# A change to a kernel

A Trainium2 kernel in raw Bass. Each change is traced through the code before it is run; then its result is given, and at the end why.

## The inputs

From the reference program:

~~~python
D_MODEL = 1024
BATCH = 1
SEQ = 256
DEPTH = 2
EPS = 1e-6
SB_HEADS = 8
SB_HEAD_DIM = D_MODEL // 16
SB_WIDTH = SB_HEADS * SB_HEAD_DIM
SB_BLOCK = 128
GLA_HEADS = 4
GLA_DV = D_MODEL // 8
GLA_DK = GLA_DV // 2
GLA_KW = GLA_HEADS * GLA_DK
GLA_VW = GLA_HEADS * GLA_DV
GLA_GATE_RANK = 16
GLA_GATE_NORM = 16.0
GLA_CHUNK = 64
AB_SPLITS = [SB_WIDTH, 2 * SB_WIDTH, 3 * SB_WIDTH,
             3 * SB_WIDTH + GLA_KW, 3 * SB_WIDTH + 2 * GLA_KW,
             3 * SB_WIDTH + 2 * GLA_KW + GLA_VW,
             3 * SB_WIDTH + 2 * GLA_KW + 2 * GLA_VW]
AB_IN = 3 * SB_WIDTH + 2 * GLA_KW + 2 * GLA_VW + GLA_GATE_RANK
AB_MIX = SB_WIDTH + GLA_VW
SGU_WIDTH = 2 * D_MODEL
SGU_GROUPS = 8
SGU_GROUP_DIM = SGU_WIDTH // SGU_GROUPS
SGU_CHUNK = 128
PEER_HEADS = 8
PEER_TOPK = 16
N_KEYS = 128
N_EXPERTS = N_KEYS * N_KEYS
PEER_QDIM = 256
PEER_QHALF = PEER_QDIM // 2
PEER_TOKEN_BLOCK = 128
kernel_name = "hybrid_sb_gla_sgu_peer"
_drawn_inputs = setup_inputs
def setup_inputs(seed: int = 0) -> dict:
    key = jax.random.key(seed)
    ks = jax.random.split(key, 20)
    n_even = (DEPTH + 1) // 2
    n_odd = DEPTH // 2
    nrm = jax.random.normal
    f32 = jnp.float32
    return {
        "x": nrm(ks[0], (BATCH, SEQ, D_MODEL), f32),
        "norm_mix": 1.0 + 0.02 * nrm(ks[1], (DEPTH, D_MODEL), f32),
        "norm_ffn": 1.0 + 0.02 * nrm(ks[2], (DEPTH, D_MODEL), f32),
        "ab_w_in": nrm(ks[3], (n_even, D_MODEL, AB_IN), f32) * D_MODEL ** -0.5,
        "ab_w_alpha2": nrm(ks[4], (n_even, GLA_GATE_RANK, GLA_KW), f32) * GLA_GATE_RANK ** -0.5,
        "ab_b_alpha2": 0.1 * nrm(ks[5], (n_even, GLA_KW), f32),
        "ab_gla_norm": 1.0 + 0.02 * nrm(ks[6], (n_even, GLA_VW), f32),
        "ab_w_out": nrm(ks[7], (n_even, AB_MIX, D_MODEL), f32) * AB_MIX ** -0.5,
        "c_w_in": nrm(ks[8], (n_odd, D_MODEL, 2 * SGU_WIDTH), f32) * D_MODEL ** -0.5,
        "c_v_norm": 1.0 + 0.02 * nrm(ks[9], (n_odd, SGU_WIDTH), f32),
        "c_w_spatial": nrm(ks[10], (n_odd, SGU_GROUPS, SGU_CHUNK, SGU_CHUNK), f32) * SGU_CHUNK ** -0.5,
        "c_b_spatial": 1.0 + 0.02 * nrm(ks[11], (n_odd, SGU_GROUPS, SGU_CHUNK), f32),
        "c_w_out": nrm(ks[12], (n_odd, SGU_WIDTH, D_MODEL), f32) * SGU_WIDTH ** -0.5,
        "peer_w_q": nrm(ks[13], (DEPTH, D_MODEL, PEER_HEADS * PEER_QDIM), f32) * D_MODEL ** -0.5,
        "peer_subkeys": nrm(ks[14], (DEPTH, PEER_HEADS, 2, N_KEYS, PEER_QHALF), f32) * PEER_QHALF ** -0.5,
        "peer_u": nrm(ks[15], (DEPTH, N_EXPERTS, D_MODEL), f32) * D_MODEL ** -0.5,
        "peer_v": nrm(ks[16], (DEPTH, N_EXPERTS, D_MODEL), f32) * PEER_HEADS ** -0.5,
        "final_norm": 1.0 + 0.02 * nrm(ks[17], (D_MODEL,), f32),
    }
def setup_inputs(seed=0):
    import zlib
    import numpy as np
    out = dict(_drawn_inputs(seed))
    spreads = {}
    factors = {}
    for name, (base, spread) in spreads.items():
        noise = np.random.default_rng([zlib.crc32(name.encode()), seed]).standard_normal(out[name].shape)
        drawn = base * np.exp(spread * noise) if base else spread * noise
        out[name] = __import__('jax').numpy.asarray(drawn.astype(out[name].dtype))
    for name, factor in factors.items():
        out[name] = (out[name] * factor).astype(out[name].dtype)
    return out
~~~

## The kernel

This version passes the check below. Parts that the changes do not touch are left out, as marked.

~~~python
import concourse.bass as bass
from concourse import mybir
from collections import namedtuple
from contextlib import ExitStack
P = 128
NBLK = 2
T = P * NBLK
D = 1024
KT = D // P
CH = 512
EPS = 1e-6
SBH, SBD = 8, 64
GH, GDK, GDV, GC = 4, 64, 128, 64
RANK = 16
GATE_NORM = 16.0
SGW, SGG, SGC = 2048, 8, 256
PH, TOPK, NK = 8, 16, 128
NE = PH * TOPK
NEG = -1.0e30
LOWEST = -3.0e38
SLOTS = 8
STEPS = NE
PARTS = 4
PHEADS = PH // PARTS
PQ = 2 * PHEADS
WB = 4
BATCHES = 6
N_CONSTS = 2
N_MASKS = 14
IDENT_MASKS = 2
MIX_COLS, GLA_COLS, ALPHA_COLS, BIAS_COLS = 0, 2 * KT, 2 * KT + GH, 2 * KT + GH + 2
GAIN_COLS = BIAS_COLS + SGG
VNORM_COLS = GAIN_COLS + 3 * KT
N_COLS = VNORM_COLS + SGW // P
LAST_COL = 11
VNORM_COL = 14
def banks_of(kind, args):
    return {"TRANSPOSE": lambda: 2 * len(args[0]), "PROJQK": lambda: 4, "PROJV": lambda: 1,
            "RANK": lambda: 1, "ALPHA": lambda: 1, "GQ": lambda: 1, "GK": lambda: 1, "GG": lambda: 1, "GV": lambda: 1,
            "KD": lambda: 2, "GS": lambda: NBLK, "KV": lambda: 2 if args[0] == 0 else 1, "SOUT": lambda: 1,
            "GLAREAD": lambda: 1, "GLAT": lambda: 1,
            "VEC": lambda: 2, "VVEC": lambda: 2,
            "QPROD": lambda: 1, "QDOT": lambda: 1,
            "ZPROJ": lambda: 1, "MIXG": lambda: 1, "MIXT": lambda: 1, "MIXO": lambda: 1,
            }.get(kind, lambda: 0)()
TAKES = {"HTAKE": "TRANSPOSE", "STAKE": "SOUT", "GLATAKE": "GLAT", "QTAKE": "QPROD", "DTAKE": "QDOT", "QMORE": "QPROD", "ZMORE": "ZPROJ", "OMORE": "MIXO",
         "ZTAKE": "ZPROJ", "GTAKE": "MIXG", "TTAKE": "MIXT", "OTAKE": "MIXO"}
PIECES_OF = {"QMORE": 4, "ZMORE": 2, "OMORE": 2}
def first_chunk_holds(layer, m):
    return layer == 0 and m == 0
def chunks_of(kind, args):
    if kind == "QPROD":
        layer, b, m, heads = args
        return int(layer == 1 or (b == 0 and not first_chunk_holds(layer, m)))
    if kind in ("GG", "GV"):
        return int(kind == "GG" and args[0] == 0)
    return {"PROJQK": 2, "GQ": 1, "WOUT": 2, "ZPROJ": 1, "MIXO": 2}.get(kind, 0)
def in_batch(i):
    if i < 2:
        return [(hd, 0, 0) for hd in range(4 * i, 4 * i + 4)]
    return [(hd, kb, 1) for hd in (2 * i - 4, 2 * i - 3) for kb in range(NBLK)]
STICK_BANK = (0, 1, 2, 3, 0, 1)
GAINS = ("ffn0", "ffn1", "final")
ALL = tuple(range(PHEADS))
TILES = 2 * PHEADS
Z_PIECES = 4
O_PIECES = 8
Z_ORDER = ((4, 5, 6, 7, 0, 1, 2, 3), (3, 2, 4, 5, 6, 7, 0, 1))
LOW_ROOMS = ((0, 1), (2, 3))
SCORES_ROOM, Z_HIGH_ROOM, Z_LOW_ROOM = 4, 5, 6
MORE_ROOMS = (7, 8)
N_ROOMS = 9
TK_PARTS = 6
def gather_with(layer, b, *schedules):
    behind = {}
    for step, stage in (entry for schedule in schedules for entry in schedule):
        behind.setdefault(step, []).append(stage)
    out, at = [("ACC", layer, b)], 0
    for step in range(STEPS):
        if step in behind or step + 1 == STEPS:
            out.append(("GATHER", layer, b, at, step + 1))
            out += behind.get(step, [])
            at = step + 1
    return out
def transposed(norm, *blocks):
    return [("TRANSPOSE", blocks, norm), ("HTAKE", blocks, norm)]
def scored(layer, b, m, heads):
    q = (layer, b, m, heads)
    return [("QPROD", *q)] + [("QMORE", *q, i) for i in range(1, 2 * len(heads))] + [("QTAKE", *q), ("QDOT", *q)]
def projected(at, layer, b, m, gap=2):
    q = (layer, b, m, ALL)
    steps = [int(at + gap * i) for i in range(TILES)]
    done = steps[-1] + 1
    return ([(steps[0], ("QPROD", *q))] + [(steps[i], ("QMORE", *q, i)) for i in range(1, TILES)]
            + [(done, ("QTAKE", *q)), (done + 1, ("QDOT", *q)), (done + 3, ("DTAKE", *q))])
def ranked_now(layer, b, hd):
    out = [("TOPK", layer, b, hd, part) for part in range(TK_PARTS)]
    return out[:4] + [("GEXP", layer, b, hd)] + out[4:]
def ranked(at, layer, b, hd, gap=1):
    out = [(at + gap * part, ("TOPK", layer, b, hd, part)) for part in range(TK_PARTS)]
    return out[:4] + [(at + gap * 4, ("GEXP", layer, b, hd))] + out[4:]
def normed(at, name, b):
    vec = [(at + 1, ("VEC", name, b))] if name in GAINS else []
    return [(at, ("NORM", name, (b,)))] + vec + [(at + 1, ("NMEAN", name, b)), (at + 2, ("NSCALE", name, b))]
def normed_now(name, *blocks):
    return [("NORM", name, blocks)] + [(part, name, b) for b in blocks for part in ("NMEAN", "NSCALE")]
def mixed(at, b, k):
    return [(at, ("MIXG", b, k)), (at + 2, ("GTAKE", b, k)), (at + 3, ("MIXT", b, k)), (at + 5, ("TTAKE", b, k))]
def trunk_for(b, gap, order, between={}):
    out = [(0, ("QKEYS", 1))] if b == 0 else []
    out += [(1, ("ADD", 0, b))] + normed(2, "mix1", b) + [(5, ("TRANSPOSE", (b,), "mix1")), (6, ("HTAKE", (b,), "mix1"))]
    at = 7
    for j in order:
        steps = [int(at + gap * q) for q in range(Z_PIECES)]
        out += [(steps[0], ("ZPROJ", b, j))] + [(steps[q], ("ZMORE", b, j, q)) for q in range(1, Z_PIECES)]
        end = steps[-1]
        at += gap * Z_PIECES
        out += [(end + 1, ("ZTAKE", b, j))]
        if j == 7:
            out += [(end + 2, ("VNORM", b)), (int(at), ("VVEC", b, 0)), (end + 4, ("VMEAN", b)), (end + 5, ("VSCALE", b, 0))]
        elif j < 4:
            if j == 0:
                out += [(int(at), ("VVEC", b, 1)), (int(at) + 1, ("VSCALE", b, 1))]
            if order[0] == 4:
                out += mixed(end, b, j)
            elif j == 0:
                for i, k in enumerate((2, 3, 0)):
                    out += mixed(int(at) + 2 + 2 * i, b, k)
            elif j == 1:
                out += mixed(end + 1, b, j)
        if j in between:
            out += projected(at, 1, *between[j], gap)
            at += gap * TILES
    for n in range(2):
        steps = [int(at + gap * q) for q in range(O_PIECES)]
        out += [(steps[0], ("MIXO", b, n))] + [(steps[q], ("OMORE", b, n, q)) for q in range(1, O_PIECES)]
        at += gap * O_PIECES
        out += [(steps[-1] + 2, ("OTAKE", b, n))]
    at = steps[-1] + 2
    out += normed(at + 1, "ffn1", b) + [(at + 4, ("TRANSPOSE", (b,), "ffn1")), (at + 5, ("HTAKE", (b,), "ffn1"))]
    return sorted(out + projected(at + 5, 1, b, 0, 1.5) + ranked(at + 14, 1, b, 0), key=lambda entry: entry[0])
def ranks_for(b):
    return (ranked(0, 1, b, 1) + projected(1, 1, b, 1, 1.5) + ranked(12, 1, b, 2, 2) + ranked(25, 1, b, 3, 2)
            + ranked(39, 1, b, 4, 2) + ranked(52, 1, b, 5, 2) + ranked(68, 1, b, 6, 2) + ranked(83, 1, b, 7, 2))
def parts_for(b):
    return ranks_for(b) + projected(25, 1, b, 2) + projected(53, 1, b, 3)
def parts_of_layer0():
    out = [(0, ("SOUT", 1)), (1, ("STAKE", 1)), (1, ("GLASTAT", 1)), (2, ("GLAMEAN", 1)), (3, ("GLAOUT", 1)),
           (4, ("GLAT", 1)), (5, ("GLATAKE", 1)), (6, ("SPATIAL",)), (20, ("CAUSAL",))]
    out += [(step, ("OUT", 1, n, q)) for n, steps in enumerate(((2, 3, 6, 7), (4, 5, 8, 9))) for q, step in enumerate(steps)]
    out += ranked(0, 0, 0, 1) + [(10, ("OADD", 1))] + normed(11, "ffn0", 1)
    out += [(15, ("TRANSPOSE", (1,), "ffn0")), (16, ("HTAKE", (1,), "ffn0"))]
    return (out + projected(12, 0, 0, 1, 1) + ranked(20, 0, 0, 2) + ranked(26, 0, 0, 3)
            + projected(27, 0, 0, 2) + ranked(38, 0, 0, 4, 2) + projected(38, 0, 1, 1, 5) + ranked(50, 0, 0, 5, 2)
            + projected(56, 0, 1, 2, 3) + projected(68, 0, 0, 3, 1.5) + ranked(77, 0, 0, 6) + projected(76, 0, 1, 0, 4)
            + ranked(85, 0, 0, 7, 2) + projected(91, 0, 1, 3, 4) + ranked(97, 0, 1, 0, 2) + ranked(108, 0, 1, 1, 2)
            + ranked(120, 0, 1, 2))
def rest_of_layer0():
    return (ranked(2, 0, 1, 3, 2) + ranked(14, 0, 1, 4, 2) + ranked(26, 0, 1, 5, 2) + ranked(37, 0, 1, 6, 2)
            + ranked(48, 0, 1, 7, 2))
PLAN = ([("COLS",)] + normed_now("mix0", 0) + normed_now("mix0", 1) + transposed("mix0", 0, 1)
        + [("PROJQK",), ("STICKZ", 0), ("STICKZ", 1), ("SOFT", 0), ("SOFTLN", 0), ("LOG", 0), ("SOFT", 1), ("SOFTLN", 1),
           ("LOG", 1), ("PROJV", 0), ("RANK",), ("STICKE", 0), ("ALPHA",), ("STICKE", 1), ("GQ",), ("GK",),
           ("GG", 0), ("KD",), ("GG", 1), ("GS",), ("GV", 0), ("QKEYS", 0), ("WOUT",), ("SOUT", 0), ("STAKE", 0), ("KV", 0),
           ("OUT", 0, 0, 0), ("OUT", 0, 0, 1), ("GLAREAD", 0), ("OUT", 0, 1, 0), ("OUT", 0, 1, 1),
           ("GLASTAT", 0), ("GLAMEAN", 0), ("GLAOUT", 0), ("GLAT", 0), ("GLATAKE", 0), ("OUT", 0, 0, 2), ("OUT", 0, 0, 3), ("OUT", 0, 1, 2), ("OUT", 0, 1, 3),
           ("VEC", "ffn0", 0), ("STICKZ", 2), ("STICKZ", 3), ("OADD", 0), *normed_now("ffn0", 0),
           ("TRANSPOSE", (0,), "ffn0"), ("HTAKE", (0,), "ffn0")]
        + scored(0, 0, 0, (0,)) + [("DTAKE", 0, 0, 0, (0,)), ("STICKZ", 4), ("STICKZ", 5), ("SOFT", 2, 3, 4, 5)]
        + ranked_now(0, 0, 0)
        + [("SOFTLN", 2, 3, 4, 5), ("GV", 1), ("PROJV", 1), ("LOG", 2, 3, 4, 5)] + scored(0, 0, 0, (1,))[:-1]
        + [("STICKE", 2), ("STICKE", 3), ("KV", 1), ("QDOT", 0, 0, 0, (1,)), ("DTAKE", 0, 0, 0, (1,)),
           ("STICKE", 4), ("STICKE", 5), ("GLAREAD", 1)]
        + gather_with(0, 0, parts_of_layer0())
        + gather_with(0, 1, trunk_for(0, 1.9, Z_ORDER[0]), rest_of_layer0())
        + gather_with(1, 0, ranks_for(0), trunk_for(1, 1.6, Z_ORDER[1], {4: (0, 2), 0: (0, 3)}))
        + gather_with(1, 1, [(1, ("ADD", 1, 0))], parts_for(1), normed(14, "final", 0) + [(16, ("STORE", 0))])
        + [("FINISH",)])
IDS_ORDER = {stage[1:]: k for k, stage in enumerate(s for s in PLAN if s[0] == "GEXP")}
Place = namedtuple("Place", "bank chunk x_writes banks")
def walk():
    bank = chunk = x_writes = 0
    banks, chunks = {}, {}
    for kind, *args in PLAN:
        first = (TAKES[kind], *args[:PIECES_OF.get(kind, len(args))]) if kind in TAKES else (kind, *args)
        banks[kind, *args] = banks[first] if kind in TAKES else bank
        if first == (kind, *args):
            shared = kind == "QPROD" and args[0] == 0 and args[1] == 1 and args[2] > 0
            chunks[first] = chunks["QPROD", 0, 0, *args[2:]] if shared else chunk
        yield kind, args, Place(banks[kind, *args], chunks.get(first, chunk), x_writes, banks)
        bank += banks_of(kind, args)
        chunk += chunks_of(kind, args)
        x_writes += kind in ("ADD", "OADD") or (kind == "OTAKE" and args[1] == 1)
def half_uses(kind, args, places):
    if kind == "ZPROJ":
        return (places["ZMORE", *args, 1], places["ZMORE", *args, 3])
    if kind == "MIXO":
        return tuple(places["OMORE", *args, q] for q in (1, 3, 5, 7))
    if kind == "QPROD":
        last = (0, 1, *args[2:]) if args[0] == 0 else args
        done = places["QMORE", *last, TILES - 1] if len(args[3]) == PHEADS else places["QTAKE", *args]
        return (done, done)
    return None
def weight_rooms():
    places = {stage: at for at, stage in enumerate(PLAN)}
    last_mix = [max(places["MIXT", b, k] for k in range(4)) for b in range(NBLK)]
    spans = {SCORES_ROOM: [(places["TOPK", 0, 1, PH - 1, TK_PARTS - 1], places["VEC", "final", 0])]}
# ... lines 208 to 217 left out
    for kind, args, at in walk():
        for i in range(chunks_of(kind, args)):
# ... lines 220 to 222 left out
            for half in range(2):
                if uses is None:
                    room, wait = 2 * (n % 2) + half, "used"
                    used_until[room] = places["OUT", 1, i, 3] if kind == "WOUT" else places[name]
                elif name in kept and half in kept_halves[kept[name]]:
                    room, wait = homes[kept[name]][half], None
# ... lines 229 to 235 left out
                    choice = []
                    for r in range(N_ROOMS):
                        free_from, ok = used_until[r], r < SCORES_ROOM
                        for a, z in spans.get(r, ()):
                            if a < begin and until < z:
                                free_from, ok = max(free_from, a), True
                        if ok and free_from < begin and r not in pinned:
                            choice.append((free_from, r))
                    forced = name == ("ZPROJ", 0, 2) and half == 0
                    free_from, room = max(choice, key=lambda c: c[1]) if forced else min(choice)
                    wait = "used" if used_until[room] == free_from else "span"
                    used_until[room] = end
                if wait:
                    fills[room] += 1
                place.append(room)
                number.append(fills[room])
                new.append(wait)
                if half in kept_halves.get(name, ()):
                    pinned.add(room)
            rooms.append(place)
            numbers.append(number)
            fresh.append(new)
            homes[name] = place
    return rooms, numbers, fresh
ROOMS, FILLS, LOADS = weight_rooms()
HALVES = {}
for _stage in PLAN:
    if (_stage[0] == "ZMORE" and _stage[3] == 1) or (_stage[0] == "OMORE" and _stage[3] in (1, 3, 5)):
        HALVES[_stage] = len(HALVES) + 1
BANKS = {}
QUERIES = {}
for _kind, _args, _at in walk():
    BANKS[_kind, *_args] = _at.bank
    if _kind == "QPROD":
        QUERIES[*_args,] = len(QUERIES) % 3
def trunk(nc, x_in, cols, ab_w_in, ab_w_rank, ab_w_alpha2, ab_w_out, c_w_in, c_spatial, c_w_out,
          peer_w_q, peer_keys, peer_uv, out):
    f32, i32, u32 = mybir.dt.float32, mybir.dt.int32, mybir.dt.uint32
    ALU = mybir.AluOpType
    ACT = mybir.ActivationFunctionType
    AX = mybir.AxisListType
    ctx = ExitStack()
    with ctx:
        def sb(name, shape, dt=f32):
            return ctx.enter_context(nc.sbuf_tensor(name, shape, dt))
        def sem(name):
            return ctx.enter_context(nc.semaphore(name))
        x = sb("x", [P, NBLK, D])
        h = sb("h", [P, NBLK, D])
        hT = sb("hT", [P, KT, T])
        mixT = sb("mixT", [P, KT, T])
        weights = sb("weights", [P, 2, KT, CH])
        more = sb("more", [P, 2, KT // 2, CH])
        ring = sb("ring", [P, SLOTS, 2 * D])
        z = sb("z", [P, 2 * SGW])
        scores = sb("scores", [P, 2 * PH * NK])
        scores1 = sb("scores1", [P, 2 * PH * NK])
        stick_masks = sb("stick_masks", [P, 4, P])
        last_decay = sb("last_decay", [P, 2])
        consts = sb("consts", [P, N_COLS])
        keysT = sb("keysT", [P, 2 * PH, NK])
        spatialT = sb("spatialT", [P, SGG, P])
        queries = sb("queries", [P, 3, CH])
        diag = sb("diag", [P, SLOTS, P])
        ident = sb("ident", [P, P])
        digits = sb("digits", [P, TOPK])
        w_alpha = sb("w_alpha", [RANK, GH * GDK])
# ... lines 303 to 321 left out
        acc = [ctx.enter_context(nc.psum_tensor(f"acc{k}", [P, CH], f32)) for k in range(4)]
        work = [ctx.enter_context(nc.psum_tensor(f"work{k}", [P, CH], f32)) for k in range(WB)]
        def slots(k, n=1):
            return ring[:, :, :].rearrange("p a b -> p (a b)")[:, k * D:(k + n) * D]
# ... lines 326 to 331 left out
        before = stick_masks[:, 2, :]
# ... lines 333 to 406 left out
        def await_bank(eng, n):
            eng.wait_ge(full[n % WB], n // WB + 1)
            return work[n % WB]
        def claim_bank(eng, n):
            if n >= WB:
                eng.wait_ge(free[n % WB], n // WB)
            return work[n % WB]
        def await_chunk(eng, n, halves=(0, 1)):
            for half in halves:
                eng.wait_ge(chunk_in[ROOMS[n][half]], 16 * FILLS[n][half])
            return [wide_rooms[ROOMS[n][k // 4]][:, k % 4, :] for k in range(KT)]
        def first_step(layer, b):
            return (2 * layer + b) * STEPS
        def score_rows(layer, b, hd, n=1):
            if (layer, b, hd) == (0, 0, 0):
                return first_scores
            rows = scores1 if (layer, b) == (0, 1) else scores
            return rows[:, 2 * hd * NK:2 * (hd + n) * NK]
        def head_of(tile, b, hd):
            return tile[:, b, hd * TOPK:(hd + 1) * TOPK]
        def halves(bank, n=2):
            return bank[:, :].rearrange("p (j t) -> p j t", j=n)
# ... lines 429 to 431 left out
        def _(sp):
            norms = 0
            room_used = {}
            def filled(n):
                return full[n % WB], n // WB + 1
# ... lines 437 to 450 left out
            for kind, args, at in walk():
# ... lines 452 to 458 left out
                elif kind == "PROJQK":
                    for j in range(2):
                        load_chunk(chunk + j, ab_w_in[j], 2 * [filled(bank + 2 * j + 1)])
                    sp.dma_start(w_rank[:, :, :], ab_w_rank).then_inc(consts_in, 16)
                elif kind == "PROJV" and args[0] == 0:
                    for half in range(2):
                        sp.dma_start(v_chunk[half], ab_w_in[2][:, 4 * half:4 * half + 4, :]).then_inc(v_chunk_in[half], 16)
# ... lines 466 to 469 left out
                elif kind == "GG" and args[0] == 0:
                    load_chunk(chunk, ab_w_in[5], 2 * [filled(BANKS["GG", 1])])
                elif kind == "WOUT":
                    for n in range(2):
                        load_chunk(chunk + n, ab_w_out[n], 2 * [(out_full, 3 + n)])
# ... lines 475 to 482 left out
                elif kind == "QKEYS":
                    if args[0]:
                        sp.wait_ge(*filled(BANKS["QDOT", 0, 1, 3, ALL]))
                    else:
                        sp.wait_ge(act_out, 2)
# ... lines 488 to 509 left out
        def _(pool):
            made = [0]
            def after(ins):
                made[0] += 1
                ins.then_inc(masks, 1)
# ... lines 515 to 537 left out
            for kind, args, at in walk():
# ... lines 539 to 551 left out
                elif kind == "GATHER":
                    layer, b, i0, i1 = args
                    for step in range(i0, i1):
                        t = first_step(layer, b) + step
                        pool.wait_ge(experts_ready, 1 + IDS_ORDER[layer, b, step // TOPK])
                        if t == 2:
                            n = BANKS["GV", 1]
                            pool.wait_ge(full[n % WB], n // WB + 1)
                        elif t == 4:
# ... lines 561 to 568 left out
                        pool.indirect_dma_start(
                            ring[:, t % SLOTS, :], None, uv_rows,
                            bass.IndirectOffsetOnAxis(ap=experts[:, b, step:step + 1], axis=0))\
                            .then_inc(row_in[t % SLOTS], 16)
        @block.scalar
        def _(act):
            links = [0]
            seen = {"dve": 0, "norm": 0, "root": 0}
            def link(ins):
                links[0] += 1
                ins.then_inc(act_link, 1)
                act.wait_ge(act_link, links[0])
            def await_dve():
                seen["dve"] += 1
                act.wait_ge(dve_out, seen["dve"])
            def norm(b, x_writes):
                k = seen["norm"]
                seen["norm"] += 1
                if k < NBLK:
                    act.wait_ge(x_in_sem[b], 16)
                else:
                    act.wait_ge(x_ready, x_writes)
                nc.scalar.activation(h[:, b, :], x[:, b, :], ACT.Square,
                                     accum_out=squares[:, k:k + 1]).then_inc(sq_ready, 1)
            def norm_root():
                k = seen["root"]
                seen["root"] += 1
                act.wait_ge(mean_ready, k + 1)
                nc.scalar.activation(roots[:, 1, k:k + 1], roots[:, 0, k:k + 1], ACT.Sqrt).then_inc(root_ready, 1)
            def take_hT(n, b):
                for half in range(2):
                    w = await_bank(act, n + half)
                    nc.scalar.activation(hT[:, half * 4:half * 4 + 4, b * P:(b + 1) * P], halves(w, 4), ACT.Copy)\
                        .then_inc(free[(n + half) % WB], 1)
            act.dma_start(w_alpha[:, :], ab_w_alpha2).then_inc(consts_in, 16)
            def stick_soft(batches):
                for i in batches:
                    act.wait_ge(scores_full, i + 1)
                    last = nc.scalar.activation(stick[i], acc[STICK_BANK[i]][:, :], ACT.Abs)
                link(last)
                for i in batches:
                    last = nc.scalar.activation(stick[i], stick[i], ACT.Exp, scale=-1.0)
                link(last)
            def stick_ln(batches):
                for i in batches:
                    nc.scalar.activation(stick[i], stick[i], ACT.Ln, bias=1.0).then_inc(soft_ready, 1)
            def stick_prob(i):
                act.wait_ge(exp_ready, i + 1)
                w = acc[STICK_BANK[i]]
                if i < 2:
                    dst = prob0[:, 4 * i:4 * i + 4, :].rearrange("p j t -> p (j t)")
                else:
                    dst = prob1[:, 2 * i - 4:2 * i - 2].rearrange("p j k t -> p (j k t)")
                nc.scalar.activation(dst, w[:, :], ACT.Exp).then_inc(prob_ready, 1)
            for kind, args, at in walk():
# ... lines 624 to 725 left out
                elif kind == "GATHER":
                    layer, b, i0, i1 = args
                    for step in range(i0, i1):
                        k = (first_step(layer, b) + step) % SLOTS
                        act.wait_ge(dots_done, first_step(layer, b) + step + 1)
                        link(nc.scalar.activation(gelus[:, k:k + 1], dots[:, k:k + 1], ACT.Gelu))
                        link(nc.scalar.activation(gelus[:, k:k + 1], gelus[:, k:k + 1], ACT.Copy,
# ... lines 733 to 771 left out
        def _(dve):
# ... lines 773 to 775 left out
            def link(ins):
                links[0] += 1
                ins.then_inc(dve_link, 1)
                dve.wait_ge(dve_link, links[0])
            def await_act():
                seen["act"] += 1
                dve.wait_ge(act_out, seen["act"])
            def norm_mean():
                k = seen["norm"]
                seen["norm"] += 1
                dve.wait_ge(sq_ready, k + 1)
                nc.vector.tensor_scalar(roots[:, 0, k:k + 1], squares[:, k:k + 1], 1.0 / D, EPS, ALU.mult, ALU.add)\
                    .then_inc(mean_ready, 1)
# ... lines 789 to 811 left out
            def take_keys(n0):
                dve.wait_ge(masks, N_MASKS)
                w = halves(await_bank(dve, n0))
                for j in range(2):
                    for r in range(2):
                        rows = slice(64 * r, 64 * r + 64)
                        last = nc.vector.tensor_copy(kz[rows, 2 * j + r, :], w[rows, j, :])
                last.then_inc(free[n0 % WB], 1)
            q_raw, k_raw = scT[:, 0].rearrange("p j t -> p (j t)"), scT[:, 1].rearrange("p j t -> p (j t)")
            def gla_decay():
                await_act()
                link(nc.vector.scalar_tensor_tensor(la, za, 0.0, t1, ALU.min, ALU.subtract))
                for j in range(2):
                    last = nc.vector.tensor_tensor_scan(bc[:, j * T:(j + 1) * T], resets[:, :], la[:, j * T:(j + 1) * T],
                                                        0.0, ALU.mult, ALU.add)
                link(last)
                shape = [P, 2 * T // GC, GC]
                bcc = bc.rearrange("p (c t) -> p c t", t=GC)
                nc.vector.tensor_tensor(t1.rearrange("p (c t) -> p c t", t=GC), bcc[:, :, GC - 1:GC].to_broadcast(shape),
                                        bcc, ALU.subtract).then_inc(dve_out, 1)
            def gla_take(n, dst):
                w = await_bank(dve, n)
                link(nc.vector.tensor_copy(dst, w[:, :]))
                dve.sem_inc(free[n % WB], 1)
            def gla_silu(n, b):
                await_act()
                link(nc.vector.tensor_tensor(gg[b], gg[b], work[n % WB][:, :], ALU.mult))
                dve.sem_inc(free[n % WB], 1)
# ... lines 840 to 870 left out
            def gla_mean(b):
                await_act()
                nc.vector.tensor_scalar(gla_stat[:, b, 1, :], gla_stat[:, b, 0, :], 1.0 / GDV, EPS, ALU.mult, ALU.add)\
                    .then_inc(dve_out, 1)
            def gla_norm(n, b):
                await_act()
                link(nc.vector.reciprocal(gla_stat[:, b, 1, :], gla_stat[:, b, 2, :]))
                w = work[n % WB]
                for hd in range(GH):
                    cols = slice(hd * GDV, (hd + 1) * GDV)
                    last = nc.vector.scalar_tensor_tensor(og[b][:, cols], w[:, cols], gla_stat[:, b, 1, hd:hd + 1],
                                                          gg[b][:, cols], ALU.mult, ALU.mult)
                last.then_inc(free[n % WB], 1)
            def stick_log(i):
                dve.wait_ge(soft_ready, i + 1)
                w, s = acc[STICK_BANK[i]], stick[i]
                shape = [P, 4, P] if i < 2 else [P, 2, P]
                own = s.rearrange("p (j t) -> p j t", t=P) if i < 2 else s.rearrange("p (j k t) -> p j k t", k=2, t=P)[:, :, 1, :]
                last = nc.vector.scalar_tensor_tensor(s, w[:, :], 0.0, s, ALU.max, ALU.add)
                link(last)
                nc.vector.tensor_tensor(own, own, before.unsqueeze(1).to_broadcast(shape), ALU.mult).then_inc(log_ready, 1)
            def stick_mask(i):
                dve.wait_ge(sums_full, i + 1)
                w = acc[STICK_BANK[i]]
                shape = [P, 4, P] if i < 2 else [P, 2, P]
                own = halves(w, 4) if i < 2 else w[:, :].rearrange("p (j k t) -> p j k t", k=2, t=P)[:, :, 1, :]
                nc.vector.tensor_tensor(own, own, beyond.unsqueeze(1).to_broadcast(shape), ALU.add).then_inc(exp_ready, 1)
            def top_first(values, out_v, out_i, rows):
                for k in range(rows):
                    last = nc.vector.max(out_v[:, k, 0:8], values[:, k, :])
                link(last)
                for k in range(rows):
                    nc.vector.max_index(out_i[:, k, 0:8], out_v[:, k, 0:8], values[:, k, :])
                for k in range(rows):
                    last = nc.vector.match_replace(values[:, k, :], out_v[:, k, 0:8], values[:, k, :], LOWEST)
                link(last)
            def top_second(values, out_v, out_i, rows):
                for k in range(rows):
                    last = nc.vector.max(out_v[:, k, 8:16], values[:, k, :])
                link(last)
                for k in range(rows):
                    last = nc.vector.max_index(out_i[:, k, 8:16], out_v[:, k, 8:16], values[:, k, :])
                link(last)
            def pair_sums(rows):
                shape = [P, TOPK, TOPK]
                link(nc.vector.tensor_tensor(rows.rearrange("p (a c) -> p a c", a=TOPK),
                                             top[:, 0, :].unsqueeze(2).to_broadcast(shape),
                                             top[:, 1, :].unsqueeze(1).to_broadcast(shape), ALU.add))
            def ranks():
                nc.vector.tensor_scalar(digit[:, 0, :], where[:, :], 4, None, ALU.logical_shift_right)
                nc.vector.tensor_scalar(digit[:, 1, :], where[:, :], 15, None, ALU.bitwise_and)
                link(nc.vector.tensor_copy(topf[:, :, :], topi[:, :, :]))
                link(nc.vector.tensor_copy(digitf[:, :, :], digit[:, :, :]))
            def pick(rows, q):
                hot = rows.rearrange("p (n a) -> p n a", a=TOPK)
                shape = [P, TOPK, TOPK]
                link(nc.vector.tensor_tensor(hot, digitf[:, q, :].unsqueeze(2).to_broadcast(shape),
                                             digits[:, :].unsqueeze(1).to_broadcast(shape), ALU.is_equal))
                link(nc.vector.tensor_tensor(hot, hot, topf[:, q, :].unsqueeze(1).to_broadcast(shape), ALU.mult))
                link(nc.vector.tensor_reduce(picked[:, q, :], hot, AX.X, ALU.add))
            def expert_ids(layer, b, hd):
                link(nc.vector.tensor_scalar(picked[:, 0, :], picked[:, 0, :], float(NK), float(layer * NK * NK),
                                             ALU.mult, ALU.add))
                nc.vector.tensor_tensor(head_of(experts, b, hd), picked[:, 0, :], picked[:, 1, :], ALU.add)\
                    .then_inc(experts_ready, 1)
            def gate_shift(b, hd):
                nc.vector.tensor_tensor(head_of(gates, b, hd), best[:, :], best[:, 0:1].to_broadcast([P, TOPK]),
                                        ALU.subtract).then_inc(gate_shifted, 1)
            def gate_norm(layer, b, hd):
                g = head_of(gates, b, hd)
                dve.wait_ge(gate_exp, 1 + IDS_ORDER[layer, b, hd])
                link(nc.vector.tensor_reduce(gsum[:, 0:1], g, AX.X, ALU.add))
                link(nc.vector.reciprocal(gsum[:, 1:2], gsum[:, 0:1]))
                link(nc.vector.tensor_tensor(g, g, gsum[:, 1:2].to_broadcast([P, TOPK]), ALU.mult))
            for kind, args, at in walk():
# ... lines 946 to 999 left out
                elif kind == "NSCALE":
                    norm_scale(args[1], args[0])
                elif kind == "DTAKE":
                    layer, b, m, heads = args
                    for hd in heads:
# ... lines 1005 to 1029 left out
                elif kind == "GATHER":
                    layer, b, i0, i1 = args
                    for step in range(i0, i1):
                        t = first_step(layer, b) + step
                        k = t % SLOTS
                        dve.wait_ge(row_in[k], 16 * (t // SLOTS + 1))
# ... lines 1036 to 1094 left out
        def _(pe):
            seen = {"norm": 0}
            def transpose(dst, src):
                return nc.tensor.matmul(dst, src, ident[:, :], is_transpose=True, start=True, stop=True)
            def make_hT(n, b):
                seen["norm"] += 1
                pe.wait_ge(h_ready, seen["norm"])
                for half in range(2):
                    w = claim_bank(pe, n + half)
                    for c in range(4):
                        k = half * 4 + c
                        last = transpose(w[:, c * P:(c + 1) * P], h[:, b, k * P:(k + 1) * P])
                    last.then_inc(full[(n + half) % WB], 1)
            def fill_transposed(n, src):
                w = claim_bank(pe, n)
                for c in range(4):
                    last = transpose(w[:, c * P:(c + 1) * P], src[:, c * P:(c + 1) * P])
                last.then_inc(full[n % WB], 1)
            def spread(n0, col):
                pe.wait_ge(cols_in, 16)
                for n in range(2):
                    w = claim_bank(pe, n0 + n)
                    for i in range(4):
                        at = col + 4 * n + i
                        last = nc.tensor.matmul(w[:, i * P:(i + 1) * P], consts[:, at:at + 1].to_broadcast([P, P]),
                                                ident[:, :], start=True, stop=True)
                    last.then_inc(full[(n0 + n) % WB], 1)
            def own_copies(n, count):
                for k in range(n, n + count):
                    pe.wait_ge(free[k % WB], k // WB + 1)
            def wide(n, wt, cols, tiles=range(CH // P)):
                width = cols.stop - cols.start
                per = CH // width
                for i, t in enumerate(tiles):
                    if i % per == 0:
                        w = claim_bank(pe, n + i // per)
                    dst = w[:, i % per * width:(i % per + 1) * width]
                    for k in range(KT):
                        last = nc.tensor.matmul(dst, wt[k][:, t * P:(t + 1) * P], hT[:, k, cols],
                                                start=(k == 0), stop=(k == KT - 1))
                    if i % per == per - 1 or i == len(tiles) - 1:
                        last.then_inc(full[(n + i // per) % WB], 1)
            def tall(n, chunk, src, b, q=0, pieces=1):
                ks = range(q * KT // pieces, (q + 1) * KT // pieces)
                wt = await_chunk(pe, chunk, sorted({k // 4 for k in ks}))
                w = work[n % WB] if q else claim_bank(pe, n)
                for k in ks:
                    last = nc.tensor.matmul(w[:, :], src[:, k, b * P:(b + 1) * P], wt[k],
                                            start=(k == 0), stop=(k == KT - 1))
                if q == pieces - 1:
                    last.then_inc(full[n % WB], 1)
                elif q == pieces // 2 - 1:
                    last.then_inc(half_used, 1)
            def query_tile(n, chunk, layer, b, m, heads, i=0):
                if first_chunk_holds(layer, m):
                    pe.wait_ge(first_chunk_in, 16)
                    wt = [first_chunk[:, k, :] for k in range(KT)]
                else:
                    wt = await_chunk(pe, chunk)
                w = work[n % WB] if i else claim_bank(pe, n)
                t = 2 * heads[0] + i
                for k in range(KT):
                    last = nc.tensor.matmul(w[:, i * P:(i + 1) * P], wt[k][:, t * P:(t + 1) * P],
                                            hT[:, k, b * P:(b + 1) * P], start=(k == 0), stop=(k == KT - 1))
                if i == 2 * len(heads) - 1:
                    last.then_inc(full[n % WB], 1)
            def sgu_out(n, chunk, b, q=0):
# ... lines 1162 to 1165 left out
                each = 2 * KT // O_PIECES
                wt = await_chunk(pe, chunk + i, (each * q % KT // 4,))
                w = work[n % WB] if q else claim_bank(pe, n)
                for k in range(each * q, each * (q + 1)):
                    last = nc.tensor.matmul(w[:, :], mixT1[:, kh * KT + k % KT, :], wt[k % KT],
                                            start=(k == 0), stop=(k == 2 * KT - 1))
                if q == O_PIECES - 1:
# ... lines 1173 to 1175 left out
            def values(n, b):
                w = claim_bank(pe, n)
                for half in range(2):
                    pe.wait_ge(v_chunk_in[half], 16)
                    for k in range(4):
                        kk = 4 * half + k
                        last = nc.tensor.matmul(w[:, :], hT[:, kk, b * P:(b + 1) * P], v_chunk[half][:, k, :],
                                                start=(kk == 0), stop=(kk == KT - 1))
                last.then_inc(full[n % WB], 1)
            def gate_input(n):
                w = claim_bank(pe, n)
                pe.wait_ge(consts_in, 16 * N_CONSTS)
                for k in range(KT):
                    last = nc.tensor.matmul(w[0:RANK, 0:T], w_rank[:, k, :], hT[:, k, :], start=(k == 0), stop=(k == KT - 1))
                last.then_inc(full[n % WB], 1)
            def gate_logits(n):
                w = claim_bank(pe, n)
                for j in range(2):
                    last = nc.tensor.matmul(w[:, j * T:(j + 1) * T], w_alpha[:, j * P:(j + 1) * P], alphaT[:, :],
                                            start=True, stop=True)
                last.then_inc(full[n % WB], 1)
            def gla_keys(n0):
                pe.wait_ge(gla_in, 1)
                for k in range(2):
                    w = claim_bank(pe, n0 + k)
                    pairs = [(c, j) for c in ((0, 1) if k == 0 else (2,)) for j in range(2)]
                    for at, (c, j) in enumerate(pairs):
                        last = transpose(w[:, at * P:(at + 1) * P], kdz[:, c, j, :])
                    last.then_inc(full[(n0 + k) % WB], 1)
            def gla_sums(n0, chunks):
                for n, c in enumerate(chunks, n0):
                    w = claim_bank(pe, n)
                    for j in range(2):
                        last = nc.tensor.matmul(w[:, j * T:(j + 1) * T], kd[:, c, j, :],
                                                v_g[c // 2][:, j * T:(j + 1) * T], start=True, stop=True)
                    last.then_inc(full[n % WB], 1)
            def gla_scores(n0):
                for b in range(NBLK):
                    w = claim_bank(pe, n0 + b)
                    for hd in range(GH):
                        last = nc.tensor.matmul(w[:, hd * P:(hd + 1) * P], kin[:, hd // 2, b * P:(b + 1) * P],
                                                qz[:, hd, b * P:(b + 1) * P], start=True, stop=True)
                    last.then_inc(full[(n0 + b) % WB], 1)
            def gla_values(n, b):
                w = claim_bank(pe, n)
                for k in range(KT):
                    if k % (KT // 2) == 0:
                        pe.wait_ge(gv_chunk_in, 16 * (2 * k // KT + 1))
                    last = nc.tensor.matmul(w[:, :], hT[:, k, b * P:(b + 1) * P], gv_chunk[:, k, :],
                                            start=(k == 0), stop=(k == KT - 1))
                last.then_inc(full[n % WB], 1)
# ... lines 1227 to 1240 left out
            def stick_score(i):
                if i == 4:
                    pe.wait_ge(x_ready, 1)
                w = acc[STICK_BANK[i]]
                for k, (hd, kb, qb) in enumerate(in_batch(i)):
                    last = nc.tensor.matmul(w[:, k * P:(k + 1) * P], kz[:, hd, kb * P:(kb + 1) * P],
                                            qT[:, hd // 2, qb * P:(qb + 1) * P],
                                            start=(k == 0), stop=True, skip_group_check=True)
                last.then_inc(scores_full, 1)
            def stick_sums(i):
                pe.wait_ge(masks, N_MASKS)
                pe.wait_ge(log_ready, i + 1)
                w, s = acc[STICK_BANK[i]], stick[i]
                last = nc.tensor.matmul(w[:, :], suffix[:, 0, :], s, start=False, stop=True, skip_group_check=True)
                if i >= 2:
                    for j in range(2):
                        last = nc.tensor.matmul(w[:, 2 * j * P:(2 * j + 1) * P], suffix[:, 1, :],
                                                s[:, (2 * j + 1) * P:(2 * j + 2) * P], start=False, stop=True,
                                                skip_group_check=True)
                last.then_inc(sums_full, 1)
            def stick_out(n, b):
                pe.wait_ge(prob_ready, BATCHES if b else 2)
                w = claim_bank(pe, n)
                for j in range(4):
                    for r in range(2):
                        hd = 2 * j + r
                        rows, cols = slice(64 * r, 64 * r + 64), slice(hd * SBD, (hd + 1) * SBD)
                        for kb in range(b + 1):
                            prob = prob1[:, hd, kb, :] if b else prob0[:, hd, :]
                            last = nc.tensor.matmul(w[rows, j * P:(j + 1) * P], v_sb[:, kb, cols], prob,
                                                    start=(kb == 0), stop=(kb == b))
                last.then_inc(full[n % WB], 1)
            pe.wait_ge(masks, IDENT_MASKS)
            for kind, args, at in walk():
                bank, chunk = at.bank, at.chunk
                if kind == "PROJQK":
                    for k in range(2):
                        wide(bank + 2 * k, await_chunk(pe, chunk + k), slice(0, T))
                elif kind == "PROJV":
                    values(bank, args[0])
                elif kind == "STICKZ":
                    if args[0] == 0:
                        own_copies(at.banks["PROJQK",], 4)
                    stick_score(args[0])
                elif kind == "STICKE":
                    stick_sums(args[0])
                elif kind == "RANK":
                    gate_input(bank)
                elif kind == "ALPHA":
                    own_copies(at.banks["RANK",], 1)
                    gate_logits(bank)
                elif kind == "GQ":
                    wide(bank, await_chunk(pe, chunk), slice(0, T), range(0, 2))
                elif kind == "GK":
                    wide(bank, await_chunk(pe, at.chunk - 1), slice(0, T), range(2, 4))
                elif kind == "GG":
                    tall(bank, chunk - args[0], hT, args[0])
                elif kind == "GV":
                    gla_values(bank, args[0])
                elif kind == "KD":
                    gla_keys(bank)
                elif kind == "GS":
                    gla_scores(bank)
                elif kind == "KV":
                    own_copies(at.banks["KD",], 2)
                    own_copies(BANKS["GV", args[0]], 1)
                    gla_sums(bank, (0, 1) if args[0] == 0 else (2,))
                elif kind == "SOUT":
                    own_copies(at.banks["PROJV", args[0]], 1)
                    stick_out(bank, args[0])
                elif kind == "GLAREAD":
                    own_copies(BANKS["GV", args[0]], 1)
                    gla_out(bank, args[0])
                elif kind == "GLAT":
                    b = args[0]
                    own_copies(at.banks["GLAREAD", b], 1)
                    fill_transposed(bank, og[b])
                elif kind == "OUT":
                    b, n, q = args
                    own_copies(BANKS["GLAT" if q >= 2 else "SOUT", b], 1)
                    wt = await_chunk(pe, at.chunk - 2 + n, (q // 2,))
                    for k in range(q * KT // 4, (q + 1) * KT // 4):
                        last = nc.tensor.matmul(acc[2 * b + n][:, :], mixT[:, k, b * P:(b + 1) * P], wt[k],
                                                start=(k == 0), stop=(k == KT - 1))
                    if q == 3:
                        last.then_inc(out_full, 1)
                elif kind == "TRANSPOSE":
                    for k, b in enumerate(args[0]):
                        make_hT(bank + 2 * k, b)
                elif kind == "HTAKE":
                    own_copies(bank, 2 * len(args[0]))
                elif kind == "QPROD":
                    query_tile(bank, chunk, *args)
                elif kind == "QMORE":
                    query_tile(bank, chunk, *args)
                elif kind == "QDOT":
                    layer, b, m, heads = args
                    pe.wait_ge(keys_in, 16 * (layer + 1))
                    own_copies(BANKS["QPROD", *args], 1)
                    w = claim_bank(pe, bank)
                    for t in range(2 * len(heads)):
                        last = nc.tensor.matmul(w[:, t * P:(t + 1) * P], queries[:, QUERIES[*args,], t * P:(t + 1) * P],
                                                keysT[:, 4 * m + 2 * heads[0] + t, :], start=True, stop=True)
                    last.then_inc(full[bank % WB], 1)
                elif kind == "ACC":
                    layer, b = args
                    pe.wait_ge(x_ready, at.x_writes)
                    if (layer, b) == (0, 0):
                        pe.wait_ge(prob_ready, BATCHES)
                    for n in range(2):
                        nc.tensor.matmul(acc[2 * b + n][:, :], ident[:, :], x[:, b, n * CH:(n + 1) * CH],
                                         start=True, stop=True)
                elif kind == "GATHER":
                    layer, b, i0, i1 = args
                    for step in range(i0, i1):
                        pe.wait_ge(diag_ready, first_step(layer, b) + step + 1)
                        k = (first_step(layer, b) + step) % SLOTS
                        for n in range(2):
                            last = nc.tensor.matmul(acc[2 * b + n][:, :], diag[:, k, :],
                                                    ring[:, k, D + n * CH:D + (n + 1) * CH],
                                                    start=False, stop=True, skip_group_check=True)
                            if n == 0 and first_step(layer, b) + step + 1 == first_step(2, 0):
                                last.then_inc(first_half_full, 1)
                        last.then_inc(rows_used, 1)
# ... lines 1365 to 1391 left out
def kernel(**inputs):
# ... lines 1393 to 1396 left out
    def chunks(w):
        k, n = w.shape
        return w.reshape(k // D, KT, P, n // CH, CH).transpose(0, 3, 2, 1, 4)
# ... lines 1400 to 1420 left out
    for name, a in laid.items():
        a = _np.ascontiguousarray(a)
        arrays[f"in_{name}"] = a
        args.append(nc.dram_tensor(f"in_{name}", a.shape, _mybir.dt.from_np(a.dtype), kind="ExternalInput").ap())
    out = nc.dram_tensor("out", (1, T, D), _mybir.dt.float32, kind="ExternalOutput").ap()
# ... lines 1426 to 1429 left out
~~~

## The check

Each version is built for the chip and then run in the instruction-level simulator with its race detector on. The run must end, and the outputs must be finite and agree with the reference within bounds. A version can fail by a data race, a semaphore race, a deadlock, NaN or inf, wrong values, a read of memory that it has not written, or a refusal by the build. The simulator fills memory that was never written with NaN and refuses most reads of bytes that still belong to an earlier tile.

## Change 1, to the kernel above

~~~diff
--- before.py
+++ after.py
@@ -147,11 +147,11 @@
 def parts_of_layer0():
     out = [(0, ("SOUT", 1)), (1, ("STAKE", 1)), (1, ("GLASTAT", 1)), (2, ("GLAMEAN", 1)), (3, ("GLAOUT", 1)),
            (4, ("GLAT", 1)), (5, ("GLATAKE", 1)), (6, ("SPATIAL",)), (20, ("CAUSAL",))]
-    out += [(step, ("OUT", 1, n, q)) for n, steps in enumerate(((2, 3, 6, 7), (4, 5, 8, 9))) for q, step in enumerate(steps)]
-    out += ranked(0, 0, 0, 1) + [(10, ("OADD", 1))] + normed(11, "ffn0", 1)
-    out += [(15, ("TRANSPOSE", (1,), "ffn0")), (16, ("HTAKE", (1,), "ffn0"))]
-    return (out + projected(12, 0, 0, 1, 1) + ranked(20, 0, 0, 2) + ranked(26, 0, 0, 3)
-            + projected(27, 0, 0, 2) + ranked(38, 0, 0, 4, 2) + projected(38, 0, 1, 1, 5) + ranked(50, 0, 0, 5, 2)
+    out += [(step, ("OUT", 1, n, q)) for n, steps in enumerate(((3, 6, 9, 18), (20, 22, 24, 26))) for q, step in enumerate(steps)]
+    out += ranked(0, 0, 0, 1) + [(27, ("OADD", 1))] + normed(28, "ffn0", 1)
+    out += [(32, ("TRANSPOSE", (1,), "ffn0")), (33, ("HTAKE", (1,), "ffn0"))]
+    return (out + projected(10, 0, 0, 1, 1.75) + ranked(20, 0, 0, 2) + ranked(26, 0, 0, 3)
+            + projected(28, 0, 0, 2, 1.9) + ranked(38, 0, 0, 4, 2) + projected(38, 0, 1, 1, 5) + ranked(50, 0, 0, 5, 2)
             + projected(56, 0, 1, 2, 3) + projected(68, 0, 0, 3, 1.5) + ranked(77, 0, 0, 6) + projected(76, 0, 1, 0, 4)
             + ranked(85, 0, 0, 7, 2) + projected(91, 0, 1, 3, 4) + ranked(97, 0, 1, 0, 2) + ranked(108, 0, 1, 1, 2)
             + ranked(120, 0, 1, 2))
@@ -168,9 +168,9 @@
            ("TRANSPOSE", (0,), "ffn0"), ("HTAKE", (0,), "ffn0")]
         + scored(0, 0, 0, (0,)) + [("DTAKE", 0, 0, 0, (0,)), ("STICKZ", 4), ("STICKZ", 5), ("SOFT", 2, 3, 4, 5)]
         + ranked_now(0, 0, 0)
-        + [("SOFTLN", 2, 3, 4, 5), ("GV", 1), ("PROJV", 1), ("LOG", 2, 3, 4, 5)] + scored(0, 0, 0, (1,))[:-1]
-        + [("STICKE", 2), ("STICKE", 3), ("KV", 1), ("QDOT", 0, 0, 0, (1,)), ("DTAKE", 0, 0, 0, (1,)),
+        + [("SOFTLN", 2, 3, 4, 5), ("GV", 1), ("PROJV", 1), ("LOG", 2, 3, 4, 5), ("STICKE", 2), ("KV", 1), ("STICKE", 3),
            ("STICKE", 4), ("STICKE", 5), ("GLAREAD", 1)]
+        + scored(0, 0, 0, (1,)) + [("DTAKE", 0, 0, 0, (1,))]
         + gather_with(0, 0, parts_of_layer0())
         + gather_with(0, 1, trunk_for(0, 1.9, Z_ORDER[0]), rest_of_layer0())
         + gather_with(1, 0, ranks_for(0), trunk_for(1, 1.6, Z_ORDER[1], {4: (0, 2), 0: (0, 3)}))
@@ -266,6 +266,8 @@
 QUERIES = {}
 for _kind, _args, _at in walk():
     BANKS[_kind, *_args] = _at.bank
+    if _kind == "WOUT":
+        OUT_CHUNK = _at.chunk
     if _kind == "QPROD":
         QUERIES[*_args,] = len(QUERIES) % 3
 def trunk(nc, x_in, cols, ab_w_in, ab_w_rank, ab_w_alpha2, ab_w_out, c_w_in, c_spatial, c_w_out,
@@ -1318,7 +1320,7 @@
                 elif kind == "OUT":
                     b, n, q = args
                     own_copies(BANKS["GLAT" if q >= 2 else "SOUT", b], 1)
-                    wt = await_chunk(pe, at.chunk - 2 + n, (q // 2,))
+                    wt = await_chunk(pe, OUT_CHUNK + n, (q // 2,))
                     for k in range(q * KT // 4, (q + 1) * KT // 4):
                         last = nc.tensor.matmul(acc[2 * b + n][:, :], mixT[:, k, b * P:(b + 1) * P], wt[k],
                                                 start=(k == 0), stop=(k == KT - 1))
~~~

### Trace

1. The hunks, in order.
   - `parts_of_layer0`: the OUT steps of block 1 become 3, 6, 9, 18 and 20, 22, 24, 26. OADD moves 10→27, the ffn0 norm 11→28, TRANSPOSE/HTAKE 15/16→32/33. The query projection m=1 starts at 10 with gap 1.75, and m=2 at 28 with gap 1.9. Touches acc[2], acc[3], work banks, `mixT`, `hT`, weight rooms, `out_full`, `x_ready`.
   - `PLAN`: head 1 of (0,0,0) moves behind GLAREAD 1, and KV 1 goes between STICKE 2 and 3. Touches work banks, `first_chunk`, `queries`, scores.
   - `OUT_CHUNK` is recorded at WOUT.
   - OUT uses `OUT_CHUNK + n`.

2. Is `OUT_CHUNK` the right number? `walk` yields WOUT before adding `chunks_of` = 2. Numbering: PROJQK 0, 1; GQ 2; GG 0 takes 3; WOUT 4, 5. So `OUT_CHUNK` = 4. The old `at.chunk - 2` was 6-2 = 4, because the QPRODs of m=0 take no chunk (`first_chunk_holds`). In the new plan QPROD (0,0,1) stands at step 10 and raises the counter to 7, so OUT at 18 would have read chunk 5 with the old expression. The constant gives 4 and 5 throughout, and it is set at module level before `trunk` runs.

3. Work banks before the gather. Let GV 1 be use a. New order: GV 1 a, PROJV 1 a+1, KV 1 a+2, GLAREAD 1 a+3, QPROD head 1 a+4, QDOT a+5, SOUT 1 a+6, GLAT 1 a+7. `claim_bank` needs use n-4 freed.
   - KV 1 needs a-2, the head 0 QPROD, whose QTAKE is long past. GLAREAD needs a-1, freed by DTAKE of head 0.
   - QPROD a+4 needs a (GV 1); KV 1 already asked for that copy through `own_copies`.
   - QDOT a+5 needs PROJV 1's copy; that stage precedes.
   - SOUT a+6 needs KV 1's bank, whose consumer is in left-out `gla_carry`; KV's plan position is earlier on every engine.
   - GLAT a+7 needs a+3, freed by `gla_norm` at GLAOUT, step 3. GLAT is at step 4 and already waits for it.
   No claim waits for a later stage.

4. Work banks inside the gather. `TILES` = 4. For m=1: int(10), int(11.75), int(13.5), int(15.25) give 10, 11, 13, 15; QTAKE 16, QDOT 17, DTAKE 19. QPROD is a+8, QDOT a+9. For m=2: 28, 29, 31, 33; QTAKE 34, QDOT 35, DTAKE 37. QPROD is a+10, TRANSPOSE at 32 takes a+11 and a+12, QDOT a+13. While a+10 is open, the claims a+11 and a+12 need a+7 (GLATAKE, 5) and a+8 (QTAKE, 16). QDOT a+13 needs a+9 (DTAKE, 19). Next, (0,1,1) at 38 is a+14 and needs a+10, freed at 34. At 33 `HTAKE` precedes QMORE, and PE waits only for ACT's two copies, which depend on transposes already issued. The rotation holds.

5. Does QMORE at 33 race with `take_hT`? QMORE reads `hT` columns 0:128 and ACT writes 128:256. The last mix0 readers of the upper columns, GV 1 and PROJV 1, are earlier matmuls on PE, and ACT waits on `full` of later transposes; the Trainium skill's TensorE page says matmuls start and complete in program order. The new b=1 reader is QPROD at 38, after HTAKE at 33 with its `own_copies`. Disjoint and ordered.

6. OUT chains. acc[2] gets q = 0..3 at 3, 6, 9, 18; acc[3] at 20 to 26. `start=(k == 0)` occurs once per chain. The gather between them writes acc[0] and acc[1] (2*b+n with b=0), and queries go to work banks, so no other `start` clears those banks' bits; the PSUM page of the Trainium skill bounds a clear to the written bank. q=0 at 3 waits for SOUT's copy (STAKE, 1); q=2 at 9 waits for GLAT's copy (GLATAKE, 5). acc[2] and acc[3] last held stick batches 2 and 3; SOUT 1 waited `prob_ready` ≥ 6 on PE before OUT.

7. `out_full` order: OUT(0,0,3), OUT(0,1,3), OUT(1,0,3) at 18 gives 3, OUT(1,1,3) at 26 gives 4. `(out_full, 3 + n)` still names the right ends. OADD at 27 follows 26; the norm at 28 uses `x_writes` after OADD; NMEAN 29, NSCALE 30, TRANSPOSE 32. The order of norms is unchanged, so the `seen["norm"]` indices match on all engines. ACC (0,1) comes after all of them.

8. Which room takes QPROD (0,0,1) at step 10? WOUT's chunks 4 and 5 hold rooms 0, 1 until OUT(1,0,3) at 18 and 2, 3 until OUT(1,1,3) at 26. Formerly both ended by 9, ahead of step 12. The chooser demands `free_from < begin`, so rooms 0 to 3 are refused, not overwritten. The chunk must go into a span room, such as `MORE_ROOMS` 7 and 8. Their spans lie in the left-out lines of `weight_rooms`; an empty choice would make `min` raise. `min(choice)` also prefers the room free longest, so an open `more` may have been the old home too. That cannot be decided from printed lines.

9. m=2 at 28: rooms 0 to 3 are free after 18 and 26, both before 28. SP blocks on `out_full` ≥ 3 or 4, which PE reaches without needing that chunk, as the chunk m=1 was loaded earlier in SP's order. No circle there. Chunk m=1 is shared with (0,1,1), ending at 53, and m=2 with (0,1,2); those ends are unchanged.

10. Moved head 1. `first_chunk` is still needed by (0,1,0) at 76, so reading it a little later finds it alive. QUERIES indices depend on QPROD order: (0,0,0,(0,)), (0,0,0,(1,)), (0,0,1), (0,0,2), (0,1,1) and on, same as before. Slots 0, 1, 2, 0, 1. Slot 0 is rewritten at QTAKE 34, long after QDOT of head 0. DTAKE of head 1 precedes TOPK (0,0,1) at step 0. GEXP order is kept, so `IDS_ORDER` is unchanged.

11. Could the later PE work block Pool's early rows? The `t == 2` wait names GV 1 through `BANKS`, a stage ahead of the move. The waits from `t == 4` on are left out. PE reaches the moved query stages without any gathered row, since they all precede GATHER in the plan.

12. STICKE 2, KV 1, STICKE 3: every engine walks the same plan, `sums_full` and `exp_ready` keep their order, and KV writes a work bank while sticks use acc. KV 1 needs GV 1 and KD copies, both earlier. Closed.

13. `mixT` for block 1 is now read until 26. The printed later rewriting, the `mixT1` stages, belongs to the second gather, after this. `spatialT` is its own tensor, so CAUSAL at 20 does not touch it.

14. Weighing: bank rotation, accumulation groups, counters and chunk numbers all close. The riskiest new access is chunk m=1 loaded while WOUT's chunks are live; `if ok and free_from < begin and r not in pinned` keeps it out of their rooms. What remains is the unseen span table. The forecast is a pass.

Verdict before the run: it passes the check (chance of passing: 75 in 100).

### Result

The version deadlocked.

~~~text
DeadlockException: Deadlock detected!
simulate(): machine quiescent with 39 timeline(s) still parked — deadlock:
  core 0 I-10077: parked on SemWait { wait: SyncWait { sync_type: semaphore, id: 105, ant_name: Some("bank_free1"), wait_mode: sem_ge_imm, wait_value: Some(11), wait_reg: None }, receive_overhead_ns: 29 }
  core 0 I-101: parked on SemWait { wait: SyncWait { sync_type: semaphore, id: 100, ant_name: Some("bank_full0"), wait_mode: sem_ge_imm, wait_value: Some(15), wait_reg: None }, receive_overhead_ns: 0 }
  core 0 I-3166: parked on SemWait { wait: SyncWait { sync_type: semaphore, id: 101, ant_name: Some("bank_full1"), wait_mode: sem_ge_imm, wait_value: Some(12), wait_reg: None }, receive_overhead_ns: 8 }
[cut]
~~~

## Trying a fix

The cut message shows waits for `bank_free1` ≥ 11 and `bank_full1` ≥ 12. Counting `banks_of` over PLAN gives QPROD (0,0,2) use 41 at step 28, VEC ("ffn0", 1) uses 42 and 43 at 29, and TRANSPOSE uses 44 and 45 at 32. PE's claim of 45 needs 41 freed. That happens at QTAKE, step 34, whose last QMORE stands behind TRANSPOSE at 33; `take_hT` waits for full 45. Step 4 left out VEC. `bank_full0` ≥ 15 names QDOT (0,1,3), use 56, likely SP's wait at QKEYS 1. The fault is `projected(28, 0, 0, 2, 1.9)`. At most three claims may follow an open projection; starting it behind VEC supplies this and keeps the moved norm and OUT steps.

~~~diff
--- before.py
+++ after.py
@@ -152,5 +152,5 @@
     out += [(32, ("TRANSPOSE", (1,), "ffn0")), (33, ("HTAKE", (1,), "ffn0"))]
     return (out + projected(10, 0, 0, 1, 1.75) + ranked(20, 0, 0, 2) + ranked(26, 0, 0, 3)
-            + projected(28, 0, 0, 2, 1.9) + ranked(38, 0, 0, 4, 2) + projected(38, 0, 1, 1, 5) + ranked(50, 0, 0, 5, 2)
+            + projected(30, 0, 0, 2, 1) + ranked(38, 0, 0, 4, 2) + projected(38, 0, 1, 1, 5) + ranked(50, 0, 0, 5, 2)
             + projected(56, 0, 1, 2, 3) + projected(68, 0, 0, 3, 1.5) + ranked(77, 0, 0, 6) + projected(76, 0, 1, 0, 4)
             + ranked(85, 0, 0, 7, 2) + projected(91, 0, 1, 3, 4) + ranked(97, 0, 1, 0, 2) + ranked(108, 0, 1, 1, 2)
~~~

VEC takes 41 and 42, QPROD 43, TRANSPOSE 44 and 45, QDOT 46. Claim 45 now needs VEC's 41, likely freed by NSCALE at 30, the same order as in the passing kernel. The tiles fall at 30 to 33, so QTAKE, QDOT and DTAKE stay at 34, 35 and 37, before head 4 is ranked at 38. Later bank numbers stay. The remaining risk is a race hidden by the deadlock, around left-out waits or room spans; a pass is more likely. Chance of passing: 80 in 100.

The patched version passed the check.

The pass bears out the bank circle. The patched version was not run on a chip. The patch cures the fault: VEC's claims now precede the open product. It gives up the start of m=2 at 28 and its 1.9 gap. That NSCALE frees 41 is a guess at left-out lines. Keeping the start at 28 with gap 1 would end the tiles at 31, before TRANSPOSE; that is untried.

## Why change 1 failed

`claim_bank` makes the tensor engine wait on `free` for the use four numbers earlier, so the fourth claim after an open product waits for that product. The rule comes from the code. In the passing kernel VEC at step 12 preceded the m=1 product in the list, so only the two transposes were claimed while it was open. The circular wait is in the program itself, so a chip would hang too (not run).

The trace in hindsight. Step 4 went wrong: "TRANSPOSE at 32 takes a+11 and a+12". It assumed that nothing claimed a bank between the query product and the transposes. `normed` contains `[(at + 1, ("VEC", name, b))] if name in GAINS`, `GAINS` contains "ffn0", and `banks_of` gives VEC two banks. The transposes are a+13 and a+14, and a+14 needs a+10, the product still open. QDOT is a+15, not a+13, and (0,1,1) at 38 is a+16, not a+14, so it needs a+12.

Step 4 repeats the error in "PE waits only for ACT's two copies" and in "The rotation holds": PE never gets past the second claim. Step 7 listed NORM, NMEAN and NSCALE and skipped VEC. Step 14's "bank rotation" among the things that "all close" falls with these.

In the patched version the product is a+12, and the transposes and QDOT keep a+13, a+14 and a+15.

To carry over. When stages are moved in a schedule with rotating banks, number every claim from the first to the last piece of each open product, including those a helper such as `normed` emits. No claim inside that span may come `WB` claims (here four) or more after the open use.
